# Attention rework: duplicated low key parts, paired query blocks in the probability-times-value product, and a re-split of the SBUF pools

A Trainium2 kernel in Tile, reviewed for correctness before it was run.

## The reference

~~~python
import jax
import jax.numpy as jnp
from jax import lax
import numpy as np
D_MODEL = 1024
BATCH = 1
SEQ = 256
DEPTH = 2
CTX_LEN = 256
GRID_W = 64
BLOCK = 128
HEAD_DIM = 64
ROPE_THETA = 10000.0
EPS = 1e-6
ML_HEADS = 4
ML_DIM = 128
ML_WIDTH = ML_HEADS * ML_DIM
WIN_Q_HEADS = 8
WIN_KV_HEADS = 2
WINDOW = 128
WIN_WIDTH = WIN_Q_HEADS * HEAD_DIM
WIN_KV_WIDTH = WIN_KV_HEADS * HEAD_DIM
GLB_Q_HEADS = 8
GLB_KV_HEADS = 2
GLB_WIDTH = GLB_Q_HEADS * HEAD_DIM
GLB_KV_WIDTH = GLB_KV_HEADS * HEAD_DIM
N_BRANCH = 3
BRANCH_WIDTH = 512
D_FF = ((8 * D_MODEL + 3 * 256 - 1) // (3 * 256)) * 256
SPLITS = (ML_WIDTH, ML_WIDTH, ML_WIDTH, ML_WIDTH, 2 * ML_HEADS, 2 * ML_HEADS,
          WIN_WIDTH, WIN_KV_WIDTH, WIN_KV_WIDTH,
          GLB_WIDTH, GLB_KV_WIDTH, GLB_KV_WIDTH,
          N_BRANCH * D_MODEL)
D_IN = sum(SPLITS)
ML_F_OFF = 4 * ML_WIDTH + 2 * ML_HEADS
kernel_name = 'hybrid_mlstm_swa_axial_gqa_dit'
def rmsnorm(x, g):
    xf = x.astype(jnp.float32)
    y = xf * lax.rsqrt(jnp.mean(xf * xf, axis=-1, keepdims=True) + EPS)
    return (y * g.astype(jnp.float32)).astype(x.dtype)
def modulate(h, shift, scale):
    return h * (1 + scale) + shift
def split_cols(p):
    idx = np.cumsum(SPLITS)[:-1].tolist()
    return jnp.split(p, idx, axis=-1)
def split_heads(a, n_heads):
    b, t, _ = a.shape
    return a.reshape(b, t, n_heads, -1).transpose(0, 2, 1, 3)
def merge_heads(a):
    b, h, t, d = a.shape
    return a.transpose(0, 2, 1, 3).reshape(b, t, h * d)
def axial_angles(n_tok):
    rows = n_tok // GRID_W
    row = jnp.broadcast_to(jnp.arange(rows)[:, None], (rows, GRID_W)).reshape(-1)
    col = jnp.broadcast_to(jnp.arange(GRID_W)[None, :], (rows, GRID_W)).reshape(-1)
    half = HEAD_DIM // 2
    inv = ROPE_THETA ** (-jnp.arange(0, half, 2, dtype=jnp.float32) / half)
    return row.astype(jnp.float32)[:, None] * inv, col.astype(jnp.float32)[:, None] * inv
def rope_1d(x, ang):
    x1, x2 = jnp.split(x, 2, axis=-1)
    cos = jnp.cos(ang).astype(x.dtype)
    sin = jnp.sin(ang).astype(x.dtype)
    return jnp.concatenate([x1 * cos - x2 * sin, x1 * sin + x2 * cos], axis=-1)
def rope_axial(x, ang_row, ang_col):
    xr, xc = jnp.split(x, 2, axis=-1)
    return jnp.concatenate([rope_1d(xr, ang_row), rope_1d(xc, ang_col)], axis=-1)
def zero_state(b, h, d):
    return (jnp.zeros((b, h, d, d), jnp.float32), jnp.zeros((b, h, d), jnp.float32),
            jnp.zeros((b, h), jnp.float32))
def mlstm_scan(q, k, v, ig, lf, state):
    b, h, t, d = q.shape
    nc = t // BLOCK
    out_dtype = q.dtype
    def to_chunks(a):
        a = a.astype(jnp.float32)
        return jnp.moveaxis(a.reshape(b, h, nc, BLOCK, *a.shape[3:]), 2, 0)
    lower = jnp.tril(jnp.ones((BLOCK, BLOCK), bool))
    scale = d ** -0.5
    def step(carry, xs):
        C, n, m = carry
        qc, kc, vc, ic, fc = xs
        qc = qc * scale
        bcum = jnp.cumsum(fc, axis=-1)
        dlog = jnp.where(lower, bcum[..., :, None] - bcum[..., None, :] + ic[..., None, :], -jnp.inf)
        inter = bcum + m[..., None]
        m_t = jnp.maximum(inter, jnp.max(dlog, axis=-1))
        w = jnp.exp(dlog - m_t[..., None])
        a = jnp.exp(inter - m_t)
        s = jnp.einsum('bhtd,bhsd->bhts', qc, kc) * w
        num = a[..., None] * jnp.einsum('bhtd,bhde->bhte', qc, C) + jnp.einsum('bhts,bhse->bhte', s, vc)
        den = a * jnp.einsum('bhtd,bhd->bht', qc, n) + jnp.sum(s, axis=-1)
        hc = num / jnp.maximum(jnp.abs(den), jnp.exp(-m_t))[..., None]
        b_end = bcum[..., -1]
        wlog = b_end[..., None] - bcum + ic
        m_new = jnp.maximum(b_end + m, jnp.max(wlog, axis=-1))
        a_c = jnp.exp(b_end + m - m_new)
        wk = jnp.exp(wlog - m_new[..., None])
        C_new = a_c[..., None, None] * C + jnp.einsum('bhs,bhsd,bhse->bhde', wk, kc, vc)
        n_new = a_c[..., None] * n + jnp.einsum('bhs,bhsd->bhd', wk, kc)
        return (C_new, n_new, m_new), hc
    xs = (to_chunks(q), to_chunks(k), to_chunks(v), to_chunks(ig), to_chunks(lf))
    state, hs = lax.scan(step, state, xs)
    return jnp.moveaxis(hs, 0, 2).reshape(b, h, t, d).astype(out_dtype), state
def flip_if(a, rev):
    return jnp.flip(a, axis=2) if rev else a
def gate_dirs(a):
    b, t, _ = a.shape
    return a.reshape(b, t, 2, ML_HEADS).transpose(2, 0, 3, 1)
def mlstm_branch(lat, ctx, norm_g, ctx_out):
    def prep(parts):
        q, k, v, _, ig, fg = parts
        return (split_heads(q, ML_HEADS), split_heads(k, ML_HEADS), split_heads(v, ML_HEADS),
                gate_dirs(ig), jax.nn.log_sigmoid(gate_dirs(fg).astype(jnp.float32)))
    lq, lk, lv, lig, llf = prep(lat)
    cq, ck, cv, cig, clf = prep(ctx)
    b = lq.shape[0]
    h_lat, h_ctx = [], []
    for dr, rev in enumerate((False, True)):
        hc, st = mlstm_scan(flip_if(cq, rev), flip_if(ck, rev), flip_if(cv, rev),
                            flip_if(cig[dr], rev), flip_if(clf[dr], rev), zero_state(b, ML_HEADS, ML_DIM))
        hl, _ = mlstm_scan(flip_if(lq, rev), flip_if(lk, rev), flip_if(lv, rev),
                           flip_if(lig[dr], rev), flip_if(llf[dr], rev), st)
        h_ctx.append(flip_if(hc, rev))
        h_lat.append(flip_if(hl, rev))
    def finish(hs, o):
        return merge_heads(rmsnorm(hs[0] + hs[1], norm_g[:, None, :])) * jax.nn.sigmoid(o)
    y_lat = finish(h_lat, lat[3])
    y_ctx = finish(h_ctx, ctx[3]) if ctx_out else None
    return y_lat, y_ctx
def window_attention(q, k, v, k_ctx, v_ctx, sink):
    b, hq, n_tok, d = q.shape
    g = k.shape[1]
    r = hq // g
    nb = n_tok // BLOCK
    n_ctx = k_ctx.shape[2]
    scale = d ** -0.5
    qb = jnp.moveaxis(q.reshape(b, g, r, nb, BLOCK, d), 3, 0)
    def band(a):
        ap = jnp.pad(a, ((0, 0), (0, 0), (BLOCK, BLOCK), (0, 0))).reshape(b, g, nb + 2, BLOCK, d)
        a3 = jnp.concatenate([ap[:, :, :-2], ap[:, :, 1:-1], ap[:, :, 2:]], axis=3)
        return jnp.moveaxis(a3, 2, 0)
    kb, vb = band(k), band(v)
    qpos = jnp.arange(n_tok).reshape(nb, BLOCK)
    kpos = jnp.arange(nb)[:, None] * BLOCK - BLOCK + jnp.arange(3 * BLOCK)[None, :]
    valid = ((jnp.abs(qpos[:, :, None] - kpos[:, None, :]) <= WINDOW)
             & (kpos[:, None, :] >= 0) & (kpos[:, None, :] < n_tok))
    sink_g = sink.astype(jnp.float32).reshape(1, g, r, 1, 1)
    def one_block(args):
        qblk, kblk, vblk, ok = args
        s_loc = jnp.where(ok, jnp.einsum('bgrqd,bgkd->bgrqk', qblk, kblk).astype(jnp.float32) * scale, -jnp.inf)
        s_ctx = jnp.einsum('bgrqd,bgkd->bgrqk', qblk, k_ctx).astype(jnp.float32) * scale
        s_snk = jnp.broadcast_to(sink_g, s_ctx.shape[:-1] + (1,))
        p = jax.nn.softmax(jnp.concatenate([s_loc, s_ctx, s_snk], axis=-1), axis=-1).astype(v.dtype)
        return (jnp.einsum('bgrqk,bgkd->bgrqd', p[..., :3 * BLOCK], vblk)
                + jnp.einsum('bgrqk,bgkd->bgrqd', p[..., 3 * BLOCK:3 * BLOCK + n_ctx], v_ctx))
    o = lax.map(one_block, (qb, kb, vb, valid))
    return jnp.moveaxis(o, 0, 3).reshape(b, hq, n_tok, d)
def global_attention(q, k_all, v_all):
    b, hq, n_tok, d = q.shape
    g = k_all.shape[1]
    r = hq // g
    nb = n_tok // BLOCK
    scale = d ** -0.5
    qb = jnp.moveaxis(q.reshape(b, g, r, nb, BLOCK, d), 3, 0)
    def one_block(qblk):
        s = jnp.einsum('bgrqd,bgkd->bgrqk', qblk, k_all).astype(jnp.float32) * scale
        p = jax.nn.softmax(s, axis=-1).astype(v_all.dtype)
        return jnp.einsum('bgrqk,bgkd->bgrqd', p, v_all)
    o = lax.map(one_block, qb)
    return jnp.moveaxis(o, 0, 3).reshape(b, hq, n_tok, d)
def ctx_attention(q, k, v, sink):
    b, hq, n_ctx, d = q.shape
    g = k.shape[1]
    r = hq // g
    s = jnp.einsum('bgrqd,bgkd->bgrqk', q.reshape(b, g, r, n_ctx, d), k).astype(jnp.float32) * d ** -0.5
    if sink is not None:
        s_snk = jnp.broadcast_to(sink.astype(jnp.float32).reshape(1, g, r, 1, 1), s.shape[:-1] + (1,))
        s = jnp.concatenate([s, s_snk], axis=-1)
    p = jax.nn.softmax(s, axis=-1)[..., :n_ctx].astype(v.dtype)
    return jnp.einsum('bgrqk,bgkd->bgrqd', p, v).reshape(b, hq, n_ctx, d)
def merge_branches(ys, gate_logits, w_br, w_o):
    gates = jnp.split(gate_logits, N_BRANCH, axis=-1)
    merged = jax.nn.sigmoid(gates[0]) * (ys[0] @ w_br[0])
    for i in range(1, N_BRANCH):
        merged = merged + jax.nn.sigmoid(gates[i]) * (ys[i] @ w_br[i])
    return merged @ w_o
def token_mixers(hx, hc, w_in, b_in, ml_norm_g, win_sink, qn_g, kn_g, w_br, w_o, ang_row, ang_col, ctx_out):
    px = split_cols(hx @ w_in + b_in)
    pc = split_cols(hc @ w_in + b_in)
    ya_x, ya_c = mlstm_branch(px[0:6], pc[0:6], ml_norm_g, ctx_out)
    wq_x = rope_axial(split_heads(px[6], WIN_Q_HEADS), ang_row, ang_col)
    wk_x = rope_axial(split_heads(px[7], WIN_KV_HEADS), ang_row, ang_col)
    wv_x = split_heads(px[8], WIN_KV_HEADS)
    wk_c = split_heads(pc[7], WIN_KV_HEADS)
    wv_c = split_heads(pc[8], WIN_KV_HEADS)
    yb_x = merge_heads(window_attention(wq_x, wk_x, wv_x, wk_c, wv_c, win_sink))
    gq_x = rope_axial(rmsnorm(split_heads(px[9], GLB_Q_HEADS), qn_g), ang_row, ang_col)
    gk_x = rope_axial(rmsnorm(split_heads(px[10], GLB_KV_HEADS), kn_g), ang_row, ang_col)
    gk_c = rmsnorm(split_heads(pc[10], GLB_KV_HEADS), kn_g)
    gv_c = split_heads(pc[11], GLB_KV_HEADS)
    k_all = jnp.concatenate([gk_c, gk_x], axis=2)
    v_all = jnp.concatenate([gv_c, split_heads(px[11], GLB_KV_HEADS)], axis=2)
    yc_x = merge_heads(global_attention(gq_x, k_all, v_all))
    out_x = merge_branches((ya_x, yb_x, yc_x), px[12], w_br, w_o)
    if not ctx_out:
        return out_x, None
    yb_c = merge_heads(ctx_attention(split_heads(pc[6], WIN_Q_HEADS), wk_c, wv_c, win_sink))
    yc_c = merge_heads(ctx_attention(rmsnorm(split_heads(pc[9], GLB_Q_HEADS), qn_g), gk_c, gv_c, None))
    out_c = merge_branches((ya_c, yb_c, yc_c), pc[12], w_br, w_o)
    return out_x, out_c
def swiglu(h, w1, w3, w2):
    return (jax.nn.silu(h @ w1) * (h @ w3)) @ w2
def setup_inputs(seed: int = 0) -> dict:
    key = jax.random.key(seed)
    ks = jax.random.split(key, 24)
    f32 = jnp.float32
    def lin(k, shape, fan_in):
        return jax.random.normal(k, shape, f32) * fan_in ** -0.5
    def gain(k, shape):
        return 1.0 + 0.05 * jax.random.normal(k, shape, f32)
    b_in = 0.02 * jax.random.normal(ks[8], (DEPTH, D_IN), f32)
    f_bias = 3.0 + 3.0 * jax.random.uniform(ks[9], (DEPTH, 2 * ML_HEADS), f32)
    b_in = b_in.at[:, ML_F_OFF:ML_F_OFF + 2 * ML_HEADS].set(f_bias)
    return {
        'x': jax.random.normal(ks[0], (BATCH, SEQ, D_MODEL), f32),
        'c': jax.random.normal(ks[1], (BATCH, D_MODEL), f32),
        'ctx': jax.random.normal(ks[2], (BATCH, CTX_LEN, D_MODEL), f32),
        'c_ctx': jax.random.normal(ks[3], (D_MODEL,), f32),
        'w_mod': lin(ks[4], (DEPTH, D_MODEL, 6 * D_MODEL), D_MODEL),
        'b_mod': 0.02 * jax.random.normal(ks[5], (DEPTH, 6 * D_MODEL), f32),
        'norm1_g': gain(ks[6], (DEPTH, D_MODEL)),
        'w_in': lin(ks[7], (DEPTH, D_MODEL, D_IN), D_MODEL),
        'b_in': b_in,
        'ml_norm_g': gain(ks[10], (DEPTH, ML_HEADS, ML_DIM)),
        'win_sink': jax.random.normal(ks[11], (DEPTH, WIN_Q_HEADS), f32),
        'qn_g': gain(ks[12], (DEPTH, HEAD_DIM)),
        'kn_g': gain(ks[13], (DEPTH, HEAD_DIM)),
        'w_br': lin(ks[14], (DEPTH, N_BRANCH, BRANCH_WIDTH, D_MODEL), BRANCH_WIDTH),
        'w_o': lin(ks[15], (DEPTH, D_MODEL, D_MODEL), D_MODEL),
        'norm2_g': gain(ks[16], (DEPTH, D_MODEL)),
        'w_ff1': lin(ks[17], (DEPTH, D_MODEL, D_FF), D_MODEL),
        'w_ff3': lin(ks[18], (DEPTH, D_MODEL, D_FF), D_MODEL),
        'w_ff2': lin(ks[19], (DEPTH, D_FF, D_MODEL), D_FF),
        'final_g': gain(ks[20], (D_MODEL,)),
    }
def reference(x, c, ctx, c_ctx, w_mod, b_mod, norm1_g, w_in, b_in, ml_norm_g, win_sink, qn_g, kn_g,
              w_br, w_o, norm2_g, w_ff1, w_ff3, w_ff2, final_g):
    ang_row, ang_col = axial_angles(x.shape[1])
    xc = ctx
    for l in range(DEPTH):
        ctx_out = l < DEPTH - 1
        mod_x = jnp.split((jax.nn.silu(c) @ w_mod[l] + b_mod[l])[:, None, :], 6, axis=-1)
        mod_c = jnp.split(jax.nn.silu(c_ctx) @ w_mod[l] + b_mod[l], 6, axis=-1)
        hx = modulate(rmsnorm(x, norm1_g[l]), mod_x[0], mod_x[1])
        hc = modulate(rmsnorm(xc, norm1_g[l]), mod_c[0], mod_c[1])
        out_x, out_c = token_mixers(hx, hc, w_in[l], b_in[l], ml_norm_g[l], win_sink[l], qn_g[l], kn_g[l],
                                    w_br[l], w_o[l], ang_row, ang_col, ctx_out)
        x = x + mod_x[2] * out_x
        hx = modulate(rmsnorm(x, norm2_g[l]), mod_x[3], mod_x[4])
        x = x + mod_x[5] * swiglu(hx, w_ff1[l], w_ff3[l], w_ff2[l])
        if ctx_out:
            xc = xc + mod_c[2] * out_c
            hc = modulate(rmsnorm(xc, norm2_g[l]), mod_c[3], mod_c[4])
            xc = xc + mod_c[5] * swiglu(hc, w_ff1[l], w_ff3[l], w_ff2[l])
    return rmsnorm(x, final_g)
_drawn_inputs = setup_inputs
def setup_inputs(seed=0):
    import zlib
    import numpy as np
    out = dict(_drawn_inputs(seed))
    spreads = {}
    factors = {'ml_norm_g': 4.197, 'win_sink': 8.0, 'qn_g': 8.0, 'kn_g': 8.0}
    for name, (base, spread) in spreads.items():
        noise = np.random.default_rng([zlib.crc32(name.encode()), seed]).standard_normal(out[name].shape)
        drawn = base * np.exp(spread * noise) if base else spread * noise
        out[name] = jnp.asarray(drawn.astype(out[name].dtype))
    for name, factor in factors.items():
        out[name] = (out[name] * factor).astype(out[name].dtype)
    return out
~~~

## The kernel before

This version passed the check below.

Parts that the change does not touch are left out, as marked.

~~~python
from contextlib import ExitStack, nullcontext
import numpy as np
import concourse.bacc as bacc
import concourse.bass as bass
import concourse.tile as tile
from concourse import mybir
from concourse.bass_utils import run_bass_kernel_spmd
F32 = mybir.dt.float32
F32R = mybir.dt.float32r
AF = mybir.ActivationFunctionType
ALU = mybir.AluOpType
I32 = mybir.dt.int32
BF16 = mybir.dt.bfloat16
PSUM = bass.MemoryType.PSUM
AHEAD = 2
RS_MAGIC, RS_B, RS_C = float(0x5F1FFFF9), 2.38924456, 0.703952253
RS_K = 0.5 * RS_C
D = 1024
SEQ = 256
CTX = 256
T = SEQ + CTX
DEPTH = 2
NKB = 8
HD = 64
EPS = 1e-6
WINDOW = 128
GRID_W = 64
NH = 4
DFF = 2816
NFF = DFF // 128
THIRDS = ((0, 8), (8, 8), (16, 6))
NEG = -1.0e30
B_Q, B_K, B_V, B_O = 0, 4, 8, 12
B_WQ, B_WK, B_WV = 16, 20, 21
B_GQ, B_GK, B_GV = 22, 26, 27
B_G = 28
NW_IN = 52
B_IF = NW_IN
NB_IN = NW_IN + 1
C_ID, C_ONE, C_BD, C_MOD, C_COS, C_SIN = 0, 128, 129, 131, 133, 389
C_MA, C_MB, C_SUM, C_STRIP, C_IFS = 645, 773, 901, 965, 1028
NCST = 1156
P_BIN = 0
P_BMOD = P_BIN + 2 * NB_IN
P_N1 = P_BMOD + 2 * 48
P_N2 = P_N1 + 16
P_FG = P_N2 + 16
P_MLG = P_FG + 8
P_QN = P_MLG + 8
P_KN = P_QN + 2
P_SINK = P_KN + 2
P_C = P_SINK + 16
NSP = P_C + 16
LATE = {2: 4, 5: 4}
MOD1 = 12
LATE0 = 8
EARLY = (1, 2, 3, 4, 5, 5, 5, 5)
WARM = (30, 10, 0, 0, 0, 0, 0, 0, 0)
FFN_MODS, OUT_MODS = 2, 6
URGENT = 50
MSB = ((2, 3), (0, 1))
class Blank:
    def __getattr__(self, _):
        return self
    def __call__(self, *args, **kwargs):
        return self
    def __getitem__(self, _):
        return self
class Net:
    def __init__(self, nc, tc, es, io, out, plan=None):
        self.nc, self.tc, self.io, self.out = nc, tc, io, out
        self.n = 0
        self.plan, self.used, self.sent, self.ready, self.ahead = plan, [], 0, {}, 0
        pool = lambda name, bufs, **kw: es.enter_context(tc.tile_pool(name=name, bufs=bufs, **kw))
        self.cp = pool("cp", 1)
        self.pools = {
            "wraw": pool("wraw", 5), "wlo": pool("wlo", 8), "whi": pool("whi", 8),
            "hx": pool("hx", 16), "m": pool("m", 9), "y": pool("y", 16), "wk": pool("wk", 5), "pt": pool("pt", 4),
            "q": pool("q", 19), "n": pool("n", 3), "g": pool("g", 2), "h": pool("h", 6),
            "sm": pool("sm", 12), "sn": pool("sn", 6), "sc": pool("sc", 8),
        }
        for name, bufs in (("mm", 3), ("s", 2), ("tr", 2), ("acc", 1)):
            self.pools[name] = pool(name, bufs, space=PSUM)
        self.cst = self.cp.tile([128, NCST], F32, name="cst")
        self.sp = self.cp.tile([128, NSP], F32, name="sp")
        self.X = self.cp.tile([128, NKB, T], F32, name="X")
        self.hb = self.cp.tile([128, 2, NW_IN - B_O], F32, name="hb")
        self.b1 = self.cp.tile([128, 8], F32, name="b1")
        self.gk = self.cp.tile([128, 52], F32, name="gk")
        self.gqb = self.cp.tile([128, 8], F32, name="gqb")
        self.hmg = self.cp.tile([128, 8], F32, name="hmg")
        self.nsk = self.cp.tile([128, 16], F32, name="nsk")
        self.sel = self.cp.tile([128, 64], F32R, name="sel")
        self.sel2 = self.cp.tile([128, 8], F32R, name="sel2")
        self.dup = self.cp.tile([128, 48], F32, name="dup")
        self.low = self.cp.tile([128, 1], F32, name="low")
        self.ident = self.cst[:, C_ID:C_ID + 128]
        self.ones = self.cst[:, C_ONE:C_ONE + 1]
        self.bd = self.cst[:, C_BD:C_BD + 2]
        self.cos = self.cst[:, C_COS:C_COS + 256]
        self.sin = self.cst[:, C_SIN:C_SIN + 256]
    def t(self, tag, shape, dt=F32):
        self.n += 1
        return self.pools[tag].tile(shape, dt, tag=tag, name=f"{tag}{self.n}")
    def big(self, tag, dt=F32):
        return self.t(tag, [128, 512], dt)
    def mm(self, out, a, b, start, stop):
        self.nc.tensor.matmul(out, a, b, start=start, stop=stop)
    def mm3(self, out, ah, al, bh, bl, start, stop):
        self.mm(out, ah, bh, start, False)
        self.mm(out, ah, bl, False, False)
        self.mm(out, al, bh, False, stop)
    def split_weights(self, hi, lo, raw, src):
        self.nc.sync.dma_start(raw, src)
        self.split(hi, lo, raw)
    def weights(self, name, idx, kb=8, width=128):
        key = (name, idx, kb, width)
        self.used.append(key)
        if self.plan is None:
            return [(self.nc, self.nc)] * (kb * 128 // width)
# ... lines 121 to 134 left out
    def weights_halves(self, name, idx, tag):
        w = []
        for c in range(2):
            raw = self.big("pt")
            hi = self.big(tag, F32R)
            lo = self.big(tag, F32R)
# ... lines 141 to 147 left out
    def gemms(self, pss, ws, xs, c0, c1):
        for k, (xh, xl) in enumerate(xs):
            for ps, w in zip(pss, ws):
                self.mm3(ps[:, :c1 - c0], w[k][0], w[k][1], xh[:, c0:c1], xl[:, c0:c1], k == 0, k == len(xs) - 1)
    def split(self, hi, lo, x):
        nc = self.nc
        nc.scalar.activation(out=hi, in_=x, func=AF.Copy)
        return nc.vector.tensor_tensor(out=lo, in0=x, in1=hi.bitcast(F32), op=ALU.subtract)
    def rms_columns(self, parts, n, inv, cols, nc_):
        nc = self.nc
# ... lines 158 to 176 left out
    def inv_rms(self, parts, n, inv, cols, nc_, tag):
# ... lines 178 to 180 left out
        for b in range(nt):
            for g in range(nc_):
                m = 128 // nc_
                self.mm(pr[g * m:g * m + m, 128 * b:128 * b + 128],
                        y[:, b * nc_ + g:b * nc_ + g + 1].to_broadcast([128, m]), self.ident, True, True)
        return pr[:, :n]
    def setup(self):
# ... lines 188 to 209 left out
        self.m1 = self.cp.tile([128, 80, 2], F32, name="m1")
        self.m2 = self.cp.tile([128, 48, 2], F32, name="m2")
        late = [self.m1[:, 8 * i:8 * i + 8, :] for i in range(10)]
        self.mod = [[self.cp.tile([128, 8, 2], F32, name=f"mod{i}") for i in range(2)] + late[:4], late[4:]]
    def mod_rows(self, g):
# ... lines 215 to 224 left out
        mr = self.t("h", [128, 256])
        nc.scalar.activation(out=mr, in_=pm[:, :256], func=AF.Copy)
        self.pending.append((g, mr, self.sel_out[:, 4 * g:4 * g + 4]))
    def mod_finish(self, keep=0):
        while len(self.pending) > keep:
# ... lines 230 to 267 left out
    def mod_upto(self, end):
# ... lines 269 to 272 left out
        self.mods = max(self.mods, end)
    def mod_columns(self, g, mr, pt):
        nc = self.nc
        for c in range(2):
            self.mm(pt[:, 2 * c:2 * c + 2], mr[:, 128 * c:128 * c + 128], self.cst[:, C_MOD:C_MOD + 2], True, True)
        nc.vector.tensor_scalar(out=self.mod[0][0][:, g, :], in0=pt[:, 0:2],
                                scalar1=self.sp[:, P_BMOD + g:P_BMOD + g + 1], scalar2=None, op0=ALU.add)
        nc.vector.tensor_scalar(out=self.mod[0][1][:, g, :], in0=pt[:, 2:4], scalar1=self.b1[:, g:g + 1],
                                scalar2=self.gk[:, g:g + 1], op0=ALU.add, op1=ALU.mult)
    def sumsq(self, parts, j, c0, c1, on_dve=False):
        nc = self.nc
        n = c1 - c0
# ... lines 285 to 292 left out
        else:
            parts.append(sq)
    def stream_rstd(self, parts, n, tag="acc"):
        return self.inv_rms(parts, n, 1.0 / D, self.ones, 1, tag)
    def new_hx(self):
# ... lines 298 to 330 left out
    def proj_v(self, l, hx):
# ... lines 332 to 341 left out
        for ps in pss:
            v.append(self.big("y"))
            self.nc.vector.tensor_tensor(out=v[-1], in0=ps, in1=bias, op=ALU.add)
        return v
    def proj_values(self, l, hx):
# ... lines 347 to 358 left out
        for ps in pss:
            v.append(self.big("q"))
            self.nc.vector.tensor_tensor(out=v[-1].rearrange("p (c k) -> p c k", c=2),
                                         in0=ps.rearrange("p (c k) -> p c k", c=2),
# ... lines 363 to 365 left out
    def rope(self, f):
# ... lines 367 to 371 left out
        nc.vector.tensor_tensor(out=f, in0=f, in1=rot, op=ALU.add)
    def proj_qk(self, l, blk, hx, n, gain, keys=False):
        return self.finish_qk(*self.start_qk(l, blk, hx, n, gain, keys))
    def start_qk(self, l, blk, hx, n, gain, keys=False):
        nc = self.nc
        ps = self.proj(l, blk, hx, 0, n)
        f = self.big("n")
        sq = None
        if gain is None or keys:
            nc.scalar.activation(out=f[:, :n], in_=ps, func=AF.Identity, bias=self.bias(l, blk))
        else:
            c = 4 * l + blk - B_GQ
            nc.scalar.activation(out=f[:, :n], in_=ps, func=AF.Identity, scale=gain, bias=self.gqb[:, c:c + 1])
        if gain is not None:
            sq = self.big("n")
            nc.scalar.activation(out=sq[:, :n], in_=ps, func=AF.Square, bias=self.bias(l, blk))
        return f, sq, n, gain, keys
    def finish_qk(self, f, sq, n, gain, keys):
        nc = self.nc
        hi = self.big("q", F32R)
        lo = self.big("q", F32R)
        scales = None
        if gain is not None and keys:
            r = self.inv_rms([sq[:, :n]], n, 1.0 / HD, self.bd, 2, "tr")
            nc.vector.scalar_tensor_tensor(out=f[:, :n], in0=f[:, :n], scalar=gain, in1=r, op0=ALU.mult, op1=ALU.mult)
        elif gain is not None:
            y = self.rms_columns([sq[:, :n]], n, 1.0 / HD, self.bd, 2)
            scales = []
            for x in (-0.125, 0.125):
                scales.append(self.t("sc", [128, 8]))
                nc.vector.tensor_scalar(out=scales[-1][:, :n // 64], in0=y, scalar1=x, scalar2=None, op0=ALU.mult)
        self.rope(f[:, :SEQ])
        f, a, b = f[:, :n], hi[:, :n], lo[:, :n]
        if not keys:
            for g, x in enumerate((a, b)):
                own, other = slice(64 * g, 64 * g + 64), slice(64 - 64 * g, 128 - 64 * g)
                nc.scalar.activation(out=x[own], in_=f[own], func=AF.Copy)
                nc.vector.tensor_tensor(out=x[other], in0=f[own], in1=x[own].bitcast(F32), op=ALU.subtract)
            return hi, lo, scales
        k2 = self.big("q", F32R)
        c = k2[:, :n]
        for g, x in enumerate((a, b)):
            own = slice(64 * g, 64 * g + 64)
            for to in (0, 64):
                nc.scalar.activation(out=x[to:to + 64], in_=f[own], func=AF.Copy)
            nc.vector.tensor_tensor(out=c[own], in0=f[own], in1=x[own].bitcast(F32), op=ALU.subtract)
        return hi, lo, k2
    def gate_weights(self, l):
        w = self.t("h", [128, 256])
        self.nc.sync.dma_start(w, self.io["w_if"][l])
        return w
    def gate_part(self, ps, w, k, x):
        r = 32 * (k % 4)
        self.mm(ps[r:r + 32], w[:, 32 * k:32 * k + 32], x, k < 4, k >= 4)
    def gate_sum(self, ps):
        sb = self.big("pt")
        self.nc.scalar.activation(out=sb, in_=ps, func=AF.Copy)
        out = self.big("tr")
        self.mm(out, self.cst[:, C_IFS:C_IFS + 128], sb, True, True)
        return out
    def gate_rows(self, l, ps):
        nc = self.nc
        g = self.bias(l, B_IF)
        ig, fg, e = [self.big("pt")[:64] for _ in range(3)]
        nc.scalar.activation(out=ig, in_=ps[:64], func=AF.Identity, bias=g[:64])
        nc.vector.tensor_scalar(out=fg, in0=ps[64:128], scalar1=g[64:128], scalar2=None, op0=ALU.add)
        nc.vector.scalar_tensor_tensor(out=e, in0=fg, scalar=-1.0, in1=fg, op0=ALU.mult, op1=ALU.max)
        nc.scalar.activation(out=e, in_=e, func=AF.Exp, scale=-1.0)
        nc.scalar.activation(out=e, in_=e, func=AF.Ln, bias=1.0)
        nc.vector.scalar_tensor_tensor(out=fg, in0=fg, scalar=0.0, in1=e, op0=ALU.min, op1=ALU.subtract)
        bc = self.big("pt")[:64]
        one = self.ones.to_broadcast([128, T])
        def scan(out, a, b, op0, op1, first):
            fa, ra = slice(SEQ, T), slice(0, SEQ)
            for lo, rev in ((0, False), (32, True)):
                p = slice(lo, lo + 32)
                if not rev:
                    nc.vector.tensor_tensor_scan(out=out[p, fa], data0=a[p, fa], data1=b[p, fa], initial=first,
                                                 op0=op0, op1=op1)
                    nc.vector.tensor_tensor_scan(out=out[p, ra], data0=a[p, ra], data1=b[p, ra],
                                                 initial=out[p, T - 1:T], op0=op0, op1=op1)
                else:
                    nc.vector.tensor_tensor_scan(out=out[p, T - 1:SEQ - 1:-1], data0=a[p, T - 1:SEQ - 1:-1],
                                                 data1=b[p, T - 1:SEQ - 1:-1], initial=first, op0=op0, op1=op1)
                    nc.vector.tensor_tensor_scan(out=out[p, SEQ - 1::-1], data0=a[p, SEQ - 1::-1],
                                                 data1=b[p, SEQ - 1::-1], initial=out[p, SEQ:SEQ + 1],
                                                 op0=op0, op1=op1)
        scan(bc, fg, one, ALU.add, ALU.min, 0.0)
        mx = self.big("pt")[:64]
        nc.vector.tensor_tensor(out=ig, in0=ig, in1=bc, op=ALU.subtract)
        scan(mx, ig, ig, ALU.max, ALU.max, 0.0)
        nc.vector.tensor_tensor(out=bc, in0=bc, in1=mx, op=ALU.add)
        nc.scalar.activation(out=bc, in_=bc, func=AF.Exp, scale=-1.0)
        return ig, mx, bc
    def gate_finish(self, ig, mx, bc):
        nc = self.nc
        pt = self.big("tr")
        for b in range(4):
            nc.tensor.transpose(pt[:, 64 * b:64 * b + 64], ig[:, 128 * b:128 * b + 128], self.ident[:64, :64])
        ut = self.t("h", [128, 256])
        nc.vector.tensor_copy(ut, pt[:, :256])
        return ut, self.stack_rows(mx, T), bc
    def stack_rows(self, rows, n):
        o = self.big("pt", F32R)
        self.nc.scalar.activation(out=o[:64, :n], in_=rows[:, :n], func=AF.Copy)
        self.nc.vector.tensor_tensor(out=o[64:, :n], in0=rows[:, :n], in1=o[:64, :n].bitcast(F32), op=ALU.subtract)
        return o
    def rep(self, rows, d, h, n, tag="tr"):
        ps = self.big(tag)
        self.mm(ps[:, :n], self.sel[:, 32 * d + h:32 * d + h + 1].to_broadcast([128, 128]), rows[:, :n], True, True)
        return ps
    def mlstm_weights(self, h, n, rows):
# ... lines 484 to 509 left out
    def mlstm_scores(self, n, half, q, k, wt):
        for sb in MSB[half]:
            s = self.big("s")
            top = n if sb >= 2 else SEQ
            self.mm(s[:, :top], k[:, 128 * sb:128 * sb + 128], q[:, :top], True, True)
            for d in range(2):
                w, lo, hi = wt[d, sb]
                self.nc.vector.scalar_tensor_tensor(out=w[:, lo:hi], in0=s[:, lo:hi], scalar=128.0 ** -0.5,
                                                    in1=w[:, lo:hi], op0=ALU.mult, op1=ALU.mult)
    def mlstm_values(self, h, n, half, v, wt, num, den):
        parts = []
        for d in range(2):
            for i, sb in enumerate(MSB[half][::1 - 2 * d]):
# ... lines 523 to 526 left out
                for a, b in pieces:
                    self.mm(num[d][:, a:b], v[sb][:, 128 * h:128 * h + 128], w[:, a:b], i + half == 0, i + half == 2)
                    parts.append((d, sb, w, a, b))
        for d, sb, w, a, b in parts:
            r, c = 4 * d + h, 32 * (2 * (sb % 2) + d)
            self.mm(den[c:c + 32, a:b], self.cst[:, C_STRIP + 31 - r:C_STRIP + 63 - r], w[:, a:b],
                    False, h == NH - 1 and half == 1)
    def mlstm_heads(self, n, q, k, v, rows, den, other):
        nums, prev = [], None
        for h in range(NH + 1):
            for half in range(2):
                if h < NH:
                    if half == 0:
                        wt = self.mlstm_weights(h, n, rows)
                    self.mlstm_scores(n, half, q[h], k[h], wt)
                if prev is not None:
                    g, ghalf, gwt = prev
                    if ghalf == 0:
                        num = [self.big("acc"), self.big("tr")]
                    self.mlstm_values(g, n, ghalf, v, gwt, num, den)
                    if ghalf == 1:
                        nums.append([self.big("y") for _ in range(2)])
                        for d in range(2):
                            self.nc.scalar.activation(out=nums[g][d][:, :n], in_=num[d][:, :n], func=AF.Copy)
                        other(g)
                prev = (h, half, wt) if h < NH else None
        return nums
    def mlstm_den(self, n, den, rows):
        nc = self.nc
        ds = self.big("pt")
        nc.scalar.activation(out=ds[:, :n], in_=den[:, :n], func=AF.Copy)
        ps = self.big("tr")
        self.mm(ps[:64, :n], self.cst[:, C_SUM:C_SUM + 64], ds[:, :n], True, True)
        r = self.big("pt")[:64]
        nc.vector.scalar_tensor_tensor(out=r[:, :n], in0=ps[:64, :n], scalar=-1.0, in1=rows[2][:, :n],
                                       op0=ALU.mult, op1=ALU.max)
# ... lines 563 to 569 left out
            ps = self.rep(r, d, h, n)
            nc.vector.tensor_tensor(out=x, in0=x, in1=ps[:, :n], op=ALU.mult)
        nc.vector.tensor_tensor(out=a, in0=a, in1=b, op=ALU.add)
        nc.scalar.activation(out=b, in_=a, func=AF.Square)
        for t in range(n // SEQ):
            c = 32 * (2 * t + h // 2)
            self.mm(sums[c:c + 32, :SEQ], self.dup[:, 15 - h % 2:47 - h % 2], b[:, SEQ * t:SEQ * t + SEQ],
                    h % 2 == 0, h % 2 == 1)
    def mlstm_rstd(self, n, sums):
        nc = self.nc
        m = 64 * (n // SEQ)
        ms, y, t = [self.t("h", [128, 256])[:m] for _ in range(3)]
        self.rsqrt(sums[:m, :SEQ], 1.0 / 128, ms, y, t)
        o = self.t("h", [128, 256], F32R)[:m]
        nc.vector.tensor_copy(o, y)
        nc.vector.scalar_tensor_tensor(out=o, in0=o.bitcast(F32), scalar=self.low[:m], in1=y, op0=ALU.mult, op1=ALU.add)
        return o
    def mlstm_out(self, l, h, n, num, rs, to):
        nc = self.nc
        a = num[:, :n]
        nc.vector.scalar_tensor_tensor(out=a, in0=to[:, :n], scalar=1.0, in1=a, op0=ALU.add, op1=ALU.mult)
        ps = self.big("tr")
        m = 64 * (n // SEQ)
        for t in range(n // SEQ):
            c = 2 * (2 * t + h // 2) + h % 2
            self.mm(ps[:, SEQ * t:SEQ * t + SEQ], self.sel2[:m, c:c + 1].to_broadcast([m, 128]), rs, True, True)
        nc.vector.scalar_tensor_tensor(out=a, in0=a, scalar=self.hmg[:, 4 * l + h:4 * l + h + 1], in1=ps[:, :n],
                                       op0=ALU.mult, op1=ALU.mult)
        hi = self.big("y", F32R)
        lo = self.big("y", F32R)
        self.split(hi[:, :n], lo[:, :n], a)
        return hi, lo
    def scores(self, l, pair, q, k, ctx, window, qb):
        nc = self.nc
        k0 = SEQ if ctx else 0
        nk = T - k0
        qs = slice(k0 + 128 * qb, k0 + 128 * qb + 128)
        ps = []
        for g in range(2):
            ks = slice(64 * g, 64 * g + 64)
            head = 4 * g + pair
            s = self.big("s")
            self.mm(s[:, :nk], q[g][:, qs], k[g][:, k0:T], True, False)
            self.mm(s[:, :nk], q[g][ks, qs], k[2][ks, k0:T], False, True)
            if window and not ctx:
                a, m = (128, C_MA) if qb == 0 else (0, C_MB)
                nc.vector.tensor_tensor(out=s[:, a:a + 128], in0=s[:, a:a + 128], in1=self.cst[:, m:m + 128],
                                        op=ALU.add)
            p = self.big("wk")
            nm = self.t("sm", [128, 1])
            ls = self.t("sm", [128, 1])
            sk = self.nsk[:, 8 * l + head:8 * l + head + 1] if window else 3.0e38
            neg, pos = -0.125, 0.125
            if q[2] is not None:
                c = 2 * (k0 // 128 + qb) + g
                neg, pos = [x[:, c:c + 1] for x in q[2]]
            nc.vector.tensor_scalar(out=p[:, :nk], in0=s[:, :nk], scalar1=neg, scalar2=sk, op0=ALU.mult,
                                    op1=ALU.min, accum_out=nm)
            nc.scalar.activation(out=p[:, :nk], in_=s[:, :nk], func=AF.Exp, scale=pos, bias=nm, accum_out=ls)
            if window:
                se = self.t("sm", [128, 1])
                nc.scalar.activation(out=se, in_=self.sp[:, P_SINK + 8 * l + head:P_SINK + 8 * l + head + 1],
                                     func=AF.Exp, bias=nm)
                nc.vector.tensor_tensor(out=ls, in0=ls, in1=se, op=ALU.add)
            nc.vector.reciprocal(out=ls, in_=ls)
            nc.vector.tensor_scalar(out=p[:, :nk], in0=p[:, :nk], scalar1=ls, scalar2=None, op0=ALU.mult)
            ps.append(p)
        return ps
    def transposed(self, ps, ctx):
        nk = SEQ if ctx else T
        nb = nk // 128
        pts = []
        for p in ps:
            pt = self.big("tr")
            for b in range(nb):
                self.nc.tensor.transpose(pt[:, 128 * b:128 * b + 128], p[:, 128 * b:128 * b + 128], self.ident)
            pts.append(self.big("pt"))
            self.nc.scalar.activation(out=pts[-1][:, :nk], in_=pt[:, :nk], func=AF.Copy)
        return pts
    def values(self, pts, v, window, ctx, qb, acc):
        k0 = SEQ if ctx else 0
        nb = (T - k0) // 128
        for b in range(nb):
            vb = k0 // 128 + b
            c = 256 * (vb % 2) + (0 if window else 128)
            for g in range(2):
                self.mm(acc[64 * g:64 * g + 64, 128 * qb:128 * qb + 128],
                        v[vb // 2][:, c + 64 * g:c + 64 * g + 64],
                        pts[g][:, 128 * b:128 * b + 128], b == 0, b == nb - 1)
    def attention(self, l, heads, n, ys, fill):
        nc = self.nc
        units = [(i, ctx, qb) for i in range(len(heads)) for ctx in ((False, True) if n == T else (False,))
                 for qb in range(2)]
        acc = None
        prev = None
        done = 0
        for u in range(len(units) + 1):
            cur = None
            if u < len(units):
                i, ctx, qb = units[u]
                pair, q, k, v, window = heads[i]()
                with self.urgent(URGENT):
                    cur = (self.scores(l, pair, q, k, ctx, window, qb), (v, window), ctx, qb, i)
            if prev is not None:
                pts = self.transposed(prev[0], prev[2])
            while done < len(fill) and done * len(units) < len(fill) * (u + 1):
                fill[done]()
                done += 1
            if prev is not None:
                _, v, ctx, qb, i = prev
                if qb == 0:
                    acc = self.big("acc")
                self.values(pts, *v, ctx, qb, acc)
                if qb == 1:
                    if ctx is False:
                        ys[i] = (self.big("y", F32R), self.big("y", F32R))
                    hi, lo = ys[i]
                    c = slice(SEQ, T) if ctx else slice(0, SEQ)
                    nc.scalar.activation(out=hi[:, c], in_=acc[:, :SEQ], func=AF.Copy)
                    nc.vector.tensor_tensor(out=lo[:, c], in0=acc[:, :SEQ], in1=hi[:, c].bitcast(F32), op=ALU.subtract)
            prev = cur
    def gate(self, l, i, j, hx, n):
        g = self.big("g")
        ps = self.proj(l, B_G + 8 * i + j, hx, 0, n)
        self.nc.scalar.activation(out=g[:, :n], in_=ps, func=AF.Tanh, scale=0.5, bias=self.hbias(l, B_G + 8 * i + j))
        return g
    def merge(self, l, i, j, g, ys, n, macc, wbr):
        nc = self.nc
        z = self.big("mm")
        self.gemm(z, wbr, ys, 0, n, koff=4 * (j % 2))
        m = macc[:, :n]
        if i == 0:
            nc.vector.scalar_tensor_tensor(out=m, in0=g[:, :n], scalar=1.0, in1=z[:, :n], op0=ALU.add, op1=ALU.mult)
        else:
            nc.vector.scalar_tensor_tensor(out=g[:, :n], in0=g[:, :n], scalar=1.0, in1=z[:, :n], op0=ALU.add,
                                           op1=ALU.mult)
            nc.vector.tensor_tensor(out=m, in0=m, in1=g[:, :n], op=ALU.add)
    def residual(self, l, which, j, ps, c0, c1):
        nc = self.nc
        for v, (a, b) in enumerate(((0, SEQ), (SEQ, T))):
            a, b = max(a, c0), min(b, c1)
            if a < b:
                nc.vector.scalar_tensor_tensor(out=self.X[:, j, a:b], in0=ps[:, a - c0:b - c0],
                                               scalar=self.mod[l][which][:, j, v:v + 1], in1=self.X[:, j, a:b],
                                               op0=ALU.mult, op1=ALU.add)
    def out_proj(self, l, name, idx, xs, n, which, norm, block=None):
        parts = [[], []]
        late = []
        spans = ((0, SEQ), (SEQ, T)) if n == T else ((0, SEQ),)
        pair = n < T and which == 5
        if pair:
            w2 = [self.weights(name, idx + j, len(xs)) for j in range(2)]
            ps2 = [self.big("mm") for _ in range(2)]
            self.gemms(ps2, w2, xs, 0, n)
        for j in range(8):
# ... lines 725 to 739 left out
            else:
                late.append((j, w))
        for s, (a, b) in enumerate(spans):
            for j, w in late:
# ... lines 744 to 750 left out
    def scaled_hx(self, hx, l, j):
        nc = self.nc
        x, sc, sh = self.X[:, j, :SEQ], self.mod[l][4][:, j, 0:1], self.mod[l][3][:, j, :]
        hi, lo = hx[j]
        nc.scalar.activation(out=hi[:, :SEQ], in_=x, func=AF.Copy, scale=sc)
        nc.vector.scalar_tensor_tensor(out=lo[:, :SEQ], in0=x, scalar=sc, in1=hi[:, :SEQ].bitcast(F32), op0=ALU.mult,
                                       op1=ALU.subtract)
        self.split(hi[:, SEQ:SEQ + 2], lo[:, SEQ:SEQ + 2], sh)
    def ffn_gate_scaled(self, p1, p3, hi, lo, rs):
        nc = self.nc
        s, b = self.big("wk"), self.t("sc", [128, 8])
        for i, ps in enumerate((p1, p3)):
            nc.vector.tensor_tensor(out=s[:, SEQ * i:SEQ * i + SEQ], in0=ps[:, :SEQ], in1=rs, op=ALU.mult)
            nc.scalar.activation(out=b[:, i:i + 1], in_=ps[:, SEQ:SEQ + 1], func=AF.Copy)
        u, w = s[:, :SEQ], s[:, SEQ:]
        nc.scalar.activation(out=u, in_=u, func=AF.Silu, bias=b[:, 0:1])
# ... lines 767 to 774 left out
    def ffn(self, l, hx, n, norm, rs):
        nc = self.nc
        for third, (m0, nm) in enumerate(THIRDS):
            gs = []
            for m in range(m0, m0 + nm):
# ... lines 780 to 788 left out
                for a, b in (((0, SEQ), (SEQ, n)) if m == 0 and n == T else ((0, n if n == T else SEQ + 2),)):
                    pss = [self.big(tags[i]) for i in range(len(ws))]
                    first = 3 if m == 0 else 0
                    self.gemms(pss[:first], ws[:first], hx, a, b)
                    for ps, w in zip(pss[first:], ws[first:]):
                        self.gemm(ps, w, hx, a, b)
                    for i, (hi, lo) in enumerate(outs):
# ... lines 796 to 804 left out
    def layer(self, l, hx, n, first, gates):
# ... lines 806 to 811 left out
        else:
# ... lines 813 to 815 left out
            q = [self.proj_f(l, B_Q + h, hx, n, "m", ps=pss[h]) for h in range(3)]
            q.append(self.proj_f(l, B_Q + 3, hx, n, "m"))
            to = [self.proj_f(l, B_O + h, hx, n, "y", AF.Tanh) for h in range(NH)]
            rows = self.gate_rows(l, self.gate_sum(gates))
            k = []
        late = lambda i: self.mod_upto(-(-MOD1 * i // 11)) if first is not None else None
        for h in range(len(k), NH):
            k.append(self.proj_f(l, B_K + h, hx, T, "m"))
            late(h)
        v = self.proj_v(l, hx)
        for h in range(NH):
            late(4 + h)
        if first is not None:
            to = []
            for h in range(NH):
                to.append(self.proj_f(l, B_O + h, hx, n, "y", AF.Tanh))
                late(8 + h)
        rows = self.gate_finish(*rows)
        den = self.big("mm")
        self.mm(den[:, :n], self.cst[:, C_STRIP:C_STRIP + 1].to_broadcast([128, 128]), self.cst[:, :n], True, False)
        wq = []
        def other(h):
            if h >= 2:
                wq.append(self.proj_qk(l, B_WQ + h - 2, hx, n, None))
        nums = self.mlstm_heads(n, q, k, v, rows, den, other)
        r = self.mlstm_den(n, den, rows)
        sums = self.big("acc")
        for h in range(NH):
            self.mlstm_sum(h, n, nums[h], r, sums)
            if h < 2:
                wq.append(self.proj_qk(l, B_WQ + h + 2, hx, n, None))
            elif h == 2:
                wk = self.proj_qk(l, B_WK, hx, T, None, True)
        rs = self.mlstm_rstd(n, sums)
        wv = self.proj_values(l, hx)
        ya = [self.mlstm_out(l, h, n, nums[h][0], rs, to[h]) for h in range(NH)]
        macc = [None] * 8
        yb, yc, gq = [None] * 4, [None] * 4, [None] * 4
# ... lines 854 to 864 left out
        def take_gk():
            st["gk"] = self.proj_qk(l, B_GK, hx, T, self.gk[:, 50 + l:51 + l], True)
        def take_gq(p):
            def first():
# ... lines 869 to 873 left out
        for p in range(4):
            gq1, gq2 = take_gq(p)
            fill += merge_items(0, 2 * p, ya)
            if p == 0:
                fill.append(take_gk)
            fill.append(gq1)
            a, b = merge_items(0, 2 * p + 1, ya)
            fill += [a, gq2, b]
        heads = [lambda p=p: (p, wq[p], wk, wv, True) for p in range(4)]
        self.attention(l, heads, n, yb, fill)
        fill = [f for j in range(8) for f in merge_items(1, j, yb)]
        heads = [lambda p=p: (p, gq[p], st["gk"], wv, False) for p in range(4)]
        self.attention(l, heads, n, yc, fill)
        mg = []
        for j in range(8):
# ... lines 889 to 891 left out
            if l == 0:
                if j == 0:
                    self.mod_dve_start()
                self.mod_upto(MOD1 + -(-(24 - MOD1) * (j + 1) // 8))
            mg.append((self.big("y", F32R), self.big("m", F32R)))
            self.split(mg[j][0][:, :n], mg[j][1][:, :n], macc[j][:, :n])
        hx2 = self.new_hx()
        rs2 = []
        def norm2(s, parts):
            a, b = ((0, SEQ), (SEQ, T))[s]
            rs = self.stream_rstd(parts, b - a)
            if n < T:
                rs2.append(self.big("pt")[:, :SEQ])
                nc.scalar.activation(out=rs2[0], in_=rs, func=AF.Copy)
                return
            for j in range(8):
# ... lines 908 to 928 left out
    def run(self):
# ... lines 930 to 932 left out
        for j in range(4):
            nc.sync.dma_start(self.X[:, 2 * j:2 * j + 2, :], self.io["x4"][j])
        self.sel_out = self.big("acc")
        zero = self.t("pt", [128, 512], BF16)
        nc.vector.memset(zero, 0.0)
        warm = self.big("mm")
        def keep_warm(n):
            for i in range(n):
                self.mm(warm, zero[:, :128], zero, True, True)
        keep_warm(WARM[0])
        self.mod_rows(0)
# ... lines 944 to 951 left out
        for g in range(8):
            for m in range(len(ws), min(5, EARLY[g])):
                if m < 4:
                    ws.append(self.weights("w_in", blocks[m]))
                else:
                    ws.append(self.weights_halves("w_in", blocks[m], "q"))
            keep_warm(WARM[g + 1])
            us.append(self.big("m"))
            nc.vector.tensor_tensor(out=us[g], in0=self.X[:, g, :], in1=rs, op=ALU.mult)
            self.modulate(hx, 0, 0, 1, g, 0, T, us[g])
# ... lines 962 to 977 left out
        nc.vector.tensor_reduce(out=self.low, in_=ident[:, :, 16:32], axis=mybir.AxisListType.XY, op=ALU.add,
                                negate=True)
        nc.vector.memset(self.dup, 0.0)
        for c in (15, 31):
# ... lines 982 to 993 left out
def shape_constants():
# ... lines 995 to 1023 left out
    return c
def pack(x, c, ctx, c_ctx, w_mod, b_mod, norm1_g, w_in, b_in, ml_norm_g, win_sink, qn_g, kn_g,
         w_br, w_o, norm2_g, w_ff1, w_ff3, w_ff2, final_g):
    f = np.float32
    o = {}
    xt = np.concatenate([x[0], ctx[0]], 0).T.reshape(4, 2, 128, T)
    o["x4"] = np.ascontiguousarray(xt.transpose(0, 2, 1, 3))
    o["cst"] = shape_constants()
# ... lines 1032 to 1062 left out
    for l in range(DEPTH):
        for i in range(3):
            w = w_br[l, i] if i == 0 else w_br[l, i][perm]
            wbr.append(blocks_of(w).reshape(4, 2, 128, 512).transpose(0, 2, 1, 3).reshape(4, 128, 1024))
    o["w_br"] = np.concatenate(wbr)
    o["w_o"] = np.concatenate([blocks_of(w_o[l]) for l in range(DEPTH)])
# ... lines 1069 to 1095 left out
def build(arrays):
    nc = bacc.Bacc("TRN2", target_bir_lowering=False, num_devices=1, dynamic_dma_scratch_size=1024)
    io = {k: nc.dram_tensor(k, a.shape, F32, kind="ExternalInput").ap() for k, a in arrays.items()}
    out = nc.dram_tensor("out", (D, SEQ), F32, kind="ExternalOutput").ap()
# ... lines 1100 to 1111 left out
~~~

## The change

The change lets every score matmul use all 128 contraction rows. The low part of each key group is stored on both partition halves, so the second matmul adds the query's high and low parts against the key's low part. The transposed probabilities of both query blocks are collected in one wide tile, so each value matmul streams 256 columns instead of 128 and the number of value matmuls halves. The SBUF for the wide tiles comes from the `q` pool, which shrinks from 19 to 15 slots.

~~~diff
--- before.py
+++ after.py
@@ -75,9 +75,9 @@
         self.cp = pool("cp", 1)
         self.pools = {
             "wraw": pool("wraw", 5), "wlo": pool("wlo", 8), "whi": pool("whi", 8),
             "hx": pool("hx", 16), "m": pool("m", 9), "y": pool("y", 16), "wk": pool("wk", 5), "pt": pool("pt", 4),
-            "q": pool("q", 19), "n": pool("n", 3), "g": pool("g", 2), "h": pool("h", 6),
+            "q": pool("q", 15), "pv": pool("pv", 2), "n": pool("n", 3), "g": pool("g", 2), "h": pool("h", 6),
             "sm": pool("sm", 12), "sn": pool("sn", 6), "sc": pool("sc", 8),
         }
         for name, bufs in (("mm", 3), ("s", 2), ("tr", 2), ("acc", 1)):
             self.pools[name] = pool(name, bufs, space=PSUM)
@@ -407,16 +407,17 @@
                 own, other = slice(64 * g, 64 * g + 64), slice(64 - 64 * g, 128 - 64 * g)
                 nc.scalar.activation(out=x[own], in_=f[own], func=AF.Copy)
                 nc.vector.tensor_tensor(out=x[other], in0=f[own], in1=x[own].bitcast(F32), op=ALU.subtract)
             return hi, lo, scales
-        k2 = self.big("q", F32R)
-        c = k2[:, :n]
+        lows = [self.big("q", F32R) for _ in range(2)]
         for g, x in enumerate((a, b)):
             own = slice(64 * g, 64 * g + 64)
             for to in (0, 64):
                 nc.scalar.activation(out=x[to:to + 64], in_=f[own], func=AF.Copy)
-            nc.vector.tensor_tensor(out=c[own], in0=f[own], in1=x[own].bitcast(F32), op=ALU.subtract)
-        return hi, lo, k2
+            for to in (0, 64):
+                nc.vector.tensor_tensor(out=lows[g][to:to + 64, :n], in0=f[own], in1=x[own].bitcast(F32),
+                                        op=ALU.subtract)
+        return hi, lo, *lows
     def gate_weights(self, l):
         w = self.t("h", [128, 256])
         self.nc.sync.dma_start(w, self.io["w_if"][l])
         return w
@@ -605,13 +606,12 @@
         nk = T - k0
         qs = slice(k0 + 128 * qb, k0 + 128 * qb + 128)
         ps = []
         for g in range(2):
-            ks = slice(64 * g, 64 * g + 64)
             head = 4 * g + pair
             s = self.big("s")
             self.mm(s[:, :nk], q[g][:, qs], k[g][:, k0:T], True, False)
-            self.mm(s[:, :nk], q[g][ks, qs], k[2][ks, k0:T], False, True)
+            self.mm(s[:, :nk], q[g][:, qs], k[2 + g][:, k0:T], False, True)
             if window and not ctx:
                 a, m = (128, C_MA) if qb == 0 else (0, C_MB)
                 nc.vector.tensor_tensor(out=s[:, a:a + 128], in0=s[:, a:a + 128], in1=self.cst[:, m:m + 128],
                                         op=ALU.add)
@@ -634,34 +634,30 @@
             nc.vector.reciprocal(out=ls, in_=ls)
             nc.vector.tensor_scalar(out=p[:, :nk], in0=p[:, :nk], scalar1=ls, scalar2=None, op0=ALU.mult)
             ps.append(p)
         return ps
-    def transposed(self, ps, ctx):
-        nk = SEQ if ctx else T
-        nb = nk // 128
-        pts = []
-        for p in ps:
+    def transposed(self, ps, ctx, qb, pts):
+        nb = (SEQ if ctx else T) // 128
+        for p, to in zip(ps, pts):
             pt = self.big("tr")
             for b in range(nb):
                 self.nc.tensor.transpose(pt[:, 128 * b:128 * b + 128], p[:, 128 * b:128 * b + 128], self.ident)
-            pts.append(self.big("pt"))
-            self.nc.scalar.activation(out=pts[-1][:, :nk], in_=pt[:, :nk], func=AF.Copy)
-        return pts
-    def values(self, pts, v, window, ctx, qb, acc):
+            self.nc.scalar.activation(
+                out=to.rearrange("p (b q) -> p b q", q=SEQ)[:, :nb, 128 * qb:128 * qb + 128],
+                in_=pt[:, :128 * nb].rearrange("p (b q) -> p b q", q=128), func=AF.Copy)
+    def values(self, pts, v, window, ctx, acc):
         k0 = SEQ if ctx else 0
         nb = (T - k0) // 128
         for b in range(nb):
             vb = k0 // 128 + b
             c = 256 * (vb % 2) + (0 if window else 128)
             for g in range(2):
-                self.mm(acc[64 * g:64 * g + 64, 128 * qb:128 * qb + 128],
-                        v[vb // 2][:, c + 64 * g:c + 64 * g + 64],
-                        pts[g][:, 128 * b:128 * b + 128], b == 0, b == nb - 1)
+                self.mm(acc[64 * g:64 * g + 64, :SEQ], v[vb // 2][:, c + 64 * g:c + 64 * g + 64],
+                        pts[g][:, SEQ * b:SEQ * b + SEQ], b == 0, b == nb - 1)
     def attention(self, l, heads, n, ys, fill):
         nc = self.nc
         units = [(i, ctx, qb) for i in range(len(heads)) for ctx in ((False, True) if n == T else (False,))
                  for qb in range(2)]
-        acc = None
         prev = None
         done = 0
         for u in range(len(units) + 1):
             cur = None
@@ -670,18 +666,19 @@
                 pair, q, k, v, window = heads[i]()
                 with self.urgent(URGENT):
                     cur = (self.scores(l, pair, q, k, ctx, window, qb), (v, window), ctx, qb, i)
             if prev is not None:
-                pts = self.transposed(prev[0], prev[2])
+                if prev[3] == 0:
+                    pts = [self.t("pv", [128, 4 * SEQ]) for _ in range(2)]
+                self.transposed(prev[0], prev[2], prev[3], pts)
             while done < len(fill) and done * len(units) < len(fill) * (u + 1):
                 fill[done]()
                 done += 1
             if prev is not None:
                 _, v, ctx, qb, i = prev
-                if qb == 0:
+                if qb == 1:
                     acc = self.big("acc")
-                self.values(pts, *v, ctx, qb, acc)
-                if qb == 1:
+                    self.values(pts, *v, ctx, acc)
                     if ctx is False:
                         ys[i] = (self.big("y", F32R), self.big("y", F32R))
                     hi, lo = ys[i]
                     c = slice(SEQ, T) if ctx else slice(0, SEQ)
~~~

## The check

The check is the build for the chip, then a run in the instruction-level simulator with its race detector on. The run must end, and the outputs must be finite and agree with the reference within bounds. The ways it can end:

A. it passes
B. a data race: two accesses to the same memory (SBUF, PSUM or DRAM) that nothing orders, a PSUM bank conflict among them
C. a semaphore race: a wait that different increments can meet, or an increment or clear that is not ordered with a wait and can change what the wait sees
D. deadlock or hang: instructions wait on each other for ever, whether the build finds the cycle, the simulator stops, or the run times out
E. NaN or inf turns up in an output or on the way
F. wrong values: finite, but they differ from the reference by more than the check allows
G. a read of memory that was never written or still holds another tile's data, or an access out of bounds
H. the build refuses the kernel: no space, an operand or instruction that the hardware rules do not allow, or a check of the builder such as low-precision accumulation
I. the chip stops the program with an error

## The review, before the run

**Slots of `q` (15): the place of greatest risk.** Before global keys are written, `wq` holds 8, `wk` 4 and `wv` 2, so 14 are taken. `take_gk` now needs 4, first written in the order hi, lows[0], lo, lows[1]. Only hi fits. lows[0] and lo wait for `wq[0]`, and lows[1] waits for `wq[1]`. gq0 takes one slot of `wq[1]` and one of `wq[2]`. gq1 takes one of `wq[2]` and one of `wq[3]`. gq2 takes one of `wq[3]` and one of `wk`, and gq3 takes two of `wk`. These readers come later in the code than the writers that wait for them, which the old count of 19 avoided.

This is a cycle only if window scores need something stuck behind the waiting fill. Scores use `s`, `wk` and `sm`. The fill uses, among others, `mm`, `n`, `g`, `sc`, PSUM for the norms, and `q`.

Layer 0 has 16 units and 25 fill items. `take_gk` and gq0's start land at u=1. The finishes of gq0 to gq3 land at u=3, 7, 10 and 14.

`n` has 3 slots, and each stuck `f` keeps one:
- gq1's `sq` waits for gk's `f`, hence for scores(7). Its finish is at u=7, after those scores.
- gq2's `sq` waits for gq0's `f`, hence for scores(11), yet its finish stands at u=10.
- gq3's `sq` waits for gq1's `f`, hence for scores(15), yet its finish stands at u=14.

If the norm's column sums use `tr`, transposed(10) queues behind gq2's norm. Scores(11) still runs: units 10 and 11 hold 4 of the 5 `wk` slots, and transposed(9) comes before that fill. The same holds for scores(15). With `mm`, the window scores are untouched. With `s`, scores(11) would queue behind a norm that waits for scores(11), and the build would deadlock.

The body of `rms_columns` is not shown. The key path passes `"tr"` to `inv_rms`, and the shown transients mostly use `tr`, so `tr` is likely.

Layer 1 has 8 units. The finishes of gq1, gq2 and gq3 land at u=3, 5 and 7, after the scores they need, so it closes under any of these tags.

**`pv` (2 slots).** The pair is taken when `prev[3] == 0`, filled by two `transposed` calls, and read by `values` at `qb == 1`. The next pair's first write follows that `values` in the code. There is no cycle.

**Coverage of `pv`.** Query block `qb` fills columns `128 * qb:128 * qb + 128` of each 256-wide block b < nb. `values` reads `SEQ * b:SEQ * b + SEQ` for the same nb, after both halves are written. For ctx the upper two blocks stay unwritten and unread.

**PSUM `acc`.** It is allocated only at `qb == 1` and holds one group per g, on partitions 0–63 and 64–127. The Trainium skill's PSUM page gives the zero region as bank times written quadrants, so the two starts do not clear each other. The evacuation reads `acc[:, :SEQ]`, all of it written.

**Keys.** `lows[g]` is written on both halves and over all `:n` columns with n = T for both callers. Its inputs `f[own]` and `x[own]` start on the same partition, and writing to the other half has a precedent in the query path. `return hi, lo, *lows` matches `k[2 + g]`.

**Numerics.** `q[g]` holds the high part on its own half and the low part on the other. The second matmul therefore adds q_hi·k_lo + q_lo·k_lo, one small correct term more than before.

**Space.** 15×2 KiB + 2×4 KiB = 38 KiB = 19×2 KiB, so the total is unchanged.

**APs and dtypes.** `to.rearrange` on a tile has a precedent in `proj_values`. Both sides are [128, nb, 128]. The low keys are written as F32R. The dry run with `Blank` accepts all the new calls.

**Ordering.** All accesses go through Tile tiles, so semaphores are generated, and no manual wait is touched.

Least trust: the `q` count of 15 against the fill order of layer 0.

A 80%, B 1%, C 1%, D 12%, E 1%, F 2%, G 1%, H 2%, I 0%.

Forecast: A.

## The result

The version passed the check. It also gave the right result on a Trainium2 chip.

## An earlier try

An earlier version of this change deadlocked:

~~~text
DeadlockException: Deadlock detected!
Tile n638_2709 (needed by I-2710, InstActivation from kernel.py::387) is waiting for a slot of tag 'n' of pool 'n' (bufs=3); all of that tag's slots are held by n518_2259, n537_2343, n637_2707.
Tile q529_2297 (needed by I-2303, InstTensorTensor from kernel.py::416) is waiting for a slot of tag 'q' of pool 'q' (bufs=13); all of that tag's slots are held by q405_1761, q406_1762, q418_1821, q419_1822, q431_1881, q432_1882, q434_1888, q435_1889, q457_2046, q458_2048, q520_2263, q521_2264, q528_2296.
Tile wk722_3010 (needed by I-3013, InstTensorScalarPtr from kernel.py::625) is waiting for a slot of tag 'wk' of pool 'wk' (bufs=5); all of that tag's slots are held by wk663_2804, wk668_2817, wk688_2887, wk693_2901, wk717_2996.
Tile s744_3088 (needed by I-3089, InstMatmult from kernel.py::108) is waiting for a slot of tag 's' of pool 's' (bufs=2); all of that tag's slots are held by s721_3006, s739_3075.
Tile mm858_3490 (needed by I-3491, InstMatmult from kernel.py::108) is waiting for a slot of tag 'mm' of pool 'mm' (bufs=3); all of that tag's slots are held by mm636_2682, mm736_3046, mm836_3410.
[cut]
~~~

From that version to this one:

~~~diff
--- before.py
+++ after.py
@@ -70,19 +70,19 @@
     def __init__(self, nc, tc, es, io, out, plan=None):
         self.nc, self.tc, self.io, self.out = nc, tc, io, out
         self.n = 0
         self.plan, self.used, self.sent, self.ready, self.ahead = plan, [], 0, {}, 0
         pool = lambda name, bufs, **kw: es.enter_context(tc.tile_pool(name=name, bufs=bufs, **kw))
         self.cp = pool("cp", 1)
         self.pools = {
             "wraw": pool("wraw", 5), "wlo": pool("wlo", 8), "whi": pool("whi", 8),
             "hx": pool("hx", 16), "m": pool("m", 9), "y": pool("y", 16), "wk": pool("wk", 5), "pt": pool("pt", 4),
-            "q": pool("q", 13), "pv": pool("pv", 2), "n": pool("n", 3), "g": pool("g", 2), "h": pool("h", 6),
+            "q": pool("q", 15), "pv": pool("pv", 2), "n": pool("n", 3), "g": pool("g", 2), "h": pool("h", 6),
             "sm": pool("sm", 12), "sn": pool("sn", 6), "sc": pool("sc", 8),
         }
         for name, bufs in (("mm", 3), ("s", 2), ("tr", 2), ("acc", 1)):
             self.pools[name] = pool(name, bufs, space=PSUM)
         self.cst = self.cp.tile([128, NCST], F32, name="cst")
         self.sp = self.cp.tile([128, NSP], F32, name="sp")
         self.X = self.cp.tile([128, NKB, T], F32, name="X")
         self.hb = self.cp.tile([128, 2, NW_IN - B_O], F32, name="hb")
         self.b1 = self.cp.tile([128, 8], F32, name="b1")
@@ -407,18 +407,19 @@
                 own, other = slice(64 * g, 64 * g + 64), slice(64 - 64 * g, 128 - 64 * g)
                 nc.scalar.activation(out=x[own], in_=f[own], func=AF.Copy)
                 nc.vector.tensor_tensor(out=x[other], in0=f[own], in1=x[own].bitcast(F32), op=ALU.subtract)
             return hi, lo, scales
         lows = [self.big("q", F32R) for _ in range(2)]
         for g, x in enumerate((a, b)):
             own = slice(64 * g, 64 * g + 64)
             for to in (0, 64):
                 nc.scalar.activation(out=x[to:to + 64], in_=f[own], func=AF.Copy)
+            for to in (0, 64):
                 nc.vector.tensor_tensor(out=lows[g][to:to + 64, :n], in0=f[own], in1=x[own].bitcast(F32),
                                         op=ALU.subtract)
         return hi, lo, *lows
     def gate_weights(self, l):
         w = self.t("h", [128, 256])
         self.nc.sync.dma_start(w, self.io["w_if"][l])
         return w
     def gate_part(self, ps, w, k, x):
         r = 32 * (k % 4)
~~~

## Which parts matter

Each of these was run through the same check:

- the change without its part at lines 411 to 418 (from `k2 = self.big("q", F32R)`) of the kernel before: was refused by the build ("IndexError: tuple index out of range /   line 980, in run: hx, gates = self.layer(0, hx, T, pss, gates) /   line 879, in layer: self.attention(l, heads, n, yb, fill)")
- the change without its part at lines 609 to 613 (from `ks = slice(64 * g, 64 * g + 64)`) of the kernel before: passed the check

## Why

**The slot count of `q` decides, and the earlier try shows how.** That try had 13 slots. Tile numbers rise in code order, and the layer-0 fill has 25 items over 16 units, taking it as starting empty since lines 869 to 873 are left out.

q520, q521 and q528 are the global key's hi, lo and `lows[0]`. The waiter q529 is its `lows[1]`, which stands in the fill of trip 1. The holders q431, q432, q434 and q435 are the window key, q457 and q458 the values, and q405, q406, q418 and q419 fit `wq[2]` and `wq[3]`. The last readers of `wq[2]` come later in the code, in scores(11).

n518 is the global key's `f`, kept until `lows[1]` is written. n537 is gq0's `f`. n637 and n638 are gq1's `f` and `sq`, item 9, trip 5. So gq1's `sq` waits for an earlier holder, n518. gq1's finish is item 11, trip 7.

gq2's start is item 15, trip 9. Its mm736 is followed by two `n` tiles and then by s739, so s739 and s744 belong to scores(10). Counting back in pairs five apart, wk717 and wk722 are scores(9), wk688 and wk693 scores(8), wk663 and wk668 scores(7). The waiter wk722 needs a slot that scores(7) gives back at transposed(7), in trip 8. That is after gq1's finish, in code that fits an order on tag `tr`. The loop closes: `lows[1]` waits for scores(11), those scores for transposed(7), that for gq1's finish, and that for `lows[1]`.

**Why 15 is enough.** A stuck norm in trip u holds back transposed(u). Scores(u) and scores(u+1) still fit, with four of five `wk` slots. With 13 the norm of trip 7 needed scores(11).

With 15, 14 slots are held before the global key. It takes the free one, two of `wq[0]` and one of `wq[1]`. Its `f` is therefore free after scores(7), which precede that norm. gq2's norm in trip 10 waits for scores(11), and gq3's in trip 14 for scores(15). Both lie within that reach. For a `q` slot the reach is somewhat longer, because the score matmuls that read the queries need `s` and not `wk`: in the earlier try s721 of scores(9) and s739 of scores(10) already held their slots while wk722 waited. How much slack that leaves was not run. Fourteen `q` slots give the same last readers by the count of `q` slots (not run).

**The second loop over `to`.** The try did the copy and the subtraction in one loop. For g = 1, `own` is 64 to 128, so at `to` = 0 the subtraction read `x[own]` before its copy. The added `for to in (0, 64):` writes both halves first. The one-loop form would have been a read of unwritten bytes, hidden behind the build's deadlock (that fault alone: not run). The order of first writes is the same in both forms, so the slots explain the deadlock.

**Keys.** `return hi, lo, *lows` and `k[2 + g]` belong together. With the key part left out the build stopped with an IndexError.

With the score part left out, group 1 read `k[2][ks, k0:T]`, which is then `lows[0]`, the low part of group 0. It still passed. The check therefore does not see this term, and its correctness rests on reading the code.

**`pv` and `acc`.** Both query blocks are written before `values` at `qb == 1`, which reads `SEQ * b:SEQ * b + SEQ` for the same blocks. In `acc` the two groups lie on partitions 0–63 and 64–127. The Trainium skill's page on PSUM says that groups in different quadrants of one bank are independent.

**Not settled.** The bodies of `rms_columns` and `rope`, and the end of the deadlock text, are not shown, so `tr` is inferred. The two repairs were not run apart.

## On a chip

The version gave the right result on a Trainium2 chip, so values are settled for that run, but the speed of the wider value matmuls is not shown. As on the simulator, a right result does not prove the key's low part, because the run with the wrong low part for group 1 passed the same check; nothing shown says what the chip does with that variant.

## The review in hindsight

The review was right, and it looked in the right place. The deciding step was the count of `wk`: "units 10 and 11 hold 4 of the 5 `wk` slots, and transposed(9) comes before that fill." The earlier try confirms the chain of `n` and `q` it drew: "gq1's `sq` waits for gk's `f`" is what n638 and n518 show. Taking `tr` for the norm's tag was a stated guess, and the try fits it.

There is one real gap. Under keys the review checked that "`f[own]` and `x[own]` start on the same partition", but not that `x[own]` is already written when the subtraction reads it for g = 1. The two separate loops over `to` answer that, and the earlier try had it wrong.

The numerics were read correctly; the run without the score part shows that a wrong low term for group 1 passes the check.

## What to carry to other kernels

When a pool shrinks, list its holders in code order and find which later reader each new waiter needs. Then follow what the waiter itself keeps: here a held `f` tile stopped a norm, the norm stopped transposes, and the transposes stopped the scores that would have freed the slot. Count how far work can run past the stuck point, for each pool on its own, since a matmul that frees an operand may need fewer pools than the work after it. A deadlock at build can hide a second fault, and a pass does not test a small correction term if the run with that term wrong also passes.
